# A change to a kernel

A Trainium2 kernel in Tile. Each change is traced through the code before it is run; then its result is given, and at the end why.

## The inputs

From the reference program:

~~~python
D_MODEL = 1024
BATCH = 1
SEQ = 1024
DEPTH = 1
N_META = 16
POOL_WIDTH = D_MODEL // 2
POOL_WINDOWS = (2, 4, 8, 16)
POOL_GROUP = POOL_WIDTH // len(POOL_WINDOWS)
N_HEADS = 8
HEAD_DIM = 64
ATTN_WIDTH = N_HEADS * HEAD_DIM
Q_BLOCK = 128
RMS_EPS = 1e-6
IN_SIZES = (POOL_WIDTH, POOL_WIDTH, ATTN_WIDTH, ATTN_WIDTH, ATTN_WIDTH, ATTN_WIDTH, N_HEADS, D_MODEL, D_MODEL)
N_IN = 2 * POOL_WIDTH + 4 * ATTN_WIDTH + N_HEADS + 2 * D_MODEL
kernel_name = "gated_pool_forgetting_attn_hybrid"
_drawn_inputs = setup_inputs
def setup_inputs(seed: int = 0) -> dict:
    key = jax.random.key(seed)
    ks = jax.random.split(key, 12)
    f0 = sum(IN_SIZES[:6])
    x = jax.random.normal(ks[0], (BATCH, SEQ, D_MODEL), jnp.float32)
    meta_tokens = jax.random.normal(ks[1], (N_META, D_MODEL), jnp.float32)
    norm_g = 1.0 + 0.02 * jax.random.normal(ks[2], (DEPTH, D_MODEL), jnp.float32)
    w_in = jax.random.normal(ks[3], (DEPTH, D_MODEL, N_IN), jnp.float32) * D_MODEL ** -0.5
    w_in = w_in.at[:, :, f0:f0 + N_HEADS].multiply(0.1)
    b_forget = (jnp.linspace(1.0, 6.0, N_HEADS, dtype=jnp.float32)[None, :]
                + 0.1 * jax.random.normal(ks[4], (DEPTH, N_HEADS), jnp.float32))
    pool_w = jax.random.normal(ks[5], (DEPTH, len(POOL_WINDOWS), POOL_GROUP, POOL_GROUP), jnp.float32) * POOL_GROUP ** -0.5
    pool_scale = 1.0 + 0.1 * jax.random.normal(ks[6], (DEPTH, POOL_WIDTH), jnp.float32)
    w_up_pool = jax.random.normal(ks[7], (DEPTH, POOL_WIDTH, D_MODEL), jnp.float32) * POOL_WIDTH ** -0.5
    w_up_attn = jax.random.normal(ks[8], (DEPTH, ATTN_WIDTH, D_MODEL), jnp.float32) * ATTN_WIDTH ** -0.5
    w_out = jax.random.normal(ks[9], (DEPTH, D_MODEL, D_MODEL), jnp.float32) * D_MODEL ** -0.5
    final_norm_g = 1.0 + 0.02 * jax.random.normal(ks[10], (D_MODEL,), jnp.float32)
    return {"x": x, "meta_tokens": meta_tokens, "norm_g": norm_g, "w_in": w_in,
            "b_forget": b_forget, "pool_w": pool_w, "pool_scale": pool_scale,
            "w_up_pool": w_up_pool, "w_up_attn": w_up_attn, "w_out": w_out,
            "final_norm_g": final_norm_g}
def setup_inputs(seed=0):
    import zlib
    import numpy as np
    out = dict(_drawn_inputs(seed))
    spreads = {}
    factors = {'meta_tokens': 5.035, 'norm_g': 6.331, 'final_norm_g': 2.922}
    for name, (base, spread) in spreads.items():
        noise = np.random.default_rng([zlib.crc32(name.encode()), seed]).standard_normal(out[name].shape)
        drawn = base * np.exp(spread * noise) if base else spread * noise
        out[name] = __import__('jax').numpy.asarray(drawn.astype(out[name].dtype))
    for name, factor in factors.items():
        out[name] = (out[name] * factor).astype(out[name].dtype)
    return out
~~~

## The kernel

This version passes the check below. Parts that the changes do not touch are left out, as marked.

~~~python
from contextlib import ExitStack
import concourse.bass as bass
import concourse.tile as tile
from concourse import mybir
from concourse._compat import with_exitstack
from concourse.masks import make_identity
F32 = mybir.dt.float32
F32R = mybir.dt.float32r
AF = mybir.ActivationFunctionType
ALU = mybir.AluOpType
AX = mybir.AxisListType
D = 1024
NM = 16
SEQ = 1024
L = NM + SEQ
KO = D // 128
H = 8
EPS = 1e-6
NEG = -1e30
KB = 128
NB = 9
KS = tuple(min(KB * b, L - KB) for b in range(NB))
OWN = L - KB * (NB - 1)
COL_U, COL_Z, COL_Q, COL_K, COL_V, COL_ZA = 0, 512, 1024, 1536, 2048, 2560
COL_F, COL_GP, COL_GA = 3072, 3080, 4104
PIECES = ((0, 384), (384, 768), (768, 1040))
# ... lines 27 to 34 stand in the diff
TAIL = 900.0
FIRST = 2200.0
NPH = 3
LAG = 2
NRC = 2
EVAC = (((0, 1),), ((0,), (1,)))
WARM = (4, 0)
def r32(ap):
    return ap.bitcast(F32)
def mm_ns(n):
    return max(n * 0.4219, 107.0)
@with_exitstack
def tile_hybrid_block(ctx, tc, x, meta, norm_g, w_in, b_forget, pool_w, pool_scale,
# ... lines 48 to 55 left out
    PS = bass.MemoryType.PSUM
# ... lines 57 to 59 left out
    cst = ctx.enter_context(tc.tile_pool(name="cst", bufs=1))
    HX = ExitStack()
    hp = HX.enter_context(tc.tile_pool(name="hp", bufs=1, side="right"))
    fill_up(cst, "lead")
    wp = ctx.enter_context(tc.tile_pool(name="wp", bufs=2))
    gp = ctx.enter_context(tc.tile_pool(name="gp", bufs=13))
    stg = ctx.enter_context(tc.tile_pool(name="stg", bufs=2))
    sm = ctx.enter_context(tc.tile_pool(name="sm", bufs=2))
    fill_up(sm, "rest")
    A = ExitStack()
    ap_ = A.enter_context(tc.tile_pool(name="ap", bufs=1))
# ... lines 71 to 76 stand in the diff
    ctx.enter_context(tc.manual_schedule(engines={mybir.EngineType.PE}))
    ident = at_.tile([128, 128], F32, name="ident")
    make_identity(nc, ident)
    epsp = cst.tile([128, 1], F32, name="epsp")
    nc.vector.memset(epsp, -0.5)
    mask = at_.tile([KB, KB], F32, name="mask")
    nc.vector.memset(mask, 0.0)
    nc.gpsimd.affine_select(out=mask, in_=mask, pattern=[[1, KB]], compare_op=ALU.is_ge, fill=NEG,
                            base=0, channel_multiplier=-1)
    tail = at_.tile([KB, OWN], F32, name="tail")
    nc.vector.memset(tail, 0.0)
    nc.gpsimd.affine_select(out=tail, in_=tail, pattern=[[1, OWN]], compare_op=ALU.is_ge, fill=NEG,
                            base=KB - OWN, channel_multiplier=-1)
    nc.gpsimd.affine_select(out=tail, in_=tail, pattern=[[0, OWN]], compare_op=ALU.is_ge, fill=NEG,
                            base=OWN - KB, channel_multiplier=1)
    own = at_.tile([KB, 1], F32, name="own")
    nc.vector.memset(own, 1.0)
    nc.gpsimd.affine_select(out=own, in_=own, pattern=[[0, 1]], compare_op=ALU.is_ge, fill=0.0,
                            base=OWN - KB, channel_multiplier=1)
    negc = at_.tile([KB, NB, H], F32, name="negc")
# ... lines 97 to 126 left out
    def split_w(srcs, pool=None, tags=("wh", "wl")):
        raw = wp.tile([128, KO, 128], F32, name="raw")
        k0 = 0
        for s in srcs:
            nc.sync.dma_start(raw[:, k0:k0 + s.shape[1], :], s)
            k0 += s.shape[1]
        hi = (pool or wp).tile([128, KO, 128], F32R, name="whi", tag=tags[0])
        lo = (pool or wp).tile([128, KO, 128], F32R, name="wlo", tag=tags[1])
        for k in range(0, KO, 4):
            nc.scalar.activation(hi[:, k:k + 4], raw[:, k:k + 4], AF.Copy)
        for k in range(0, KO, 2):
            ins = nc.gpsimd.tensor_tensor(lo[:, k:k + 2], raw[:, k:k + 2], r32(hi[:, k:k + 2]), op=ALU.subtract)
        los.append(ins)
        return hi, lo
    def w_chunk(col, **kw):
        return split_w([w_in2[:, :, col:col + 128]], **kw)
    def g_mm3(ps, terms):
        seq = [(lh, rh) for lh, ll, rh, rl in terms] + [(lh, rl) for lh, ll, rh, rl in terms] + \
              [(ll, rh) for lh, ll, rh, rl in terms]
        n = ps.shape[-1]
# ... lines 147 to 155 stand in the diff
        for _ in g:
            pass
    gb = [psG.tile([128, 512], F32, name=f"gb{j}") for j in range(2)]
    junk = gp.tile([128, D], F32, name="junk", tag="g")
    def norm_load(i):
        c0 = i * 128
        n = min(128, L - c0)
        xt = ap_.tile([128, D], F32, name="xt", tag="s", bufs=6)
        nc.sync.dma_start(xt[:n], meta if n < 128 else x2[c0:c0 + n, :])
        return xt
# ... lines 166 to 173 left out
    def norm_t(i0, xt, n, parts=(0, 1)):
        c0 = i0 * 128
        if n < 128:
            both = psT.tile([128, KO, n], F32, name="pt")
# ... lines 178 to 185 left out
        for j in parts:
            if (2 * i0 + j) % 3 == 2:
                pt = psG.tile([128, 4, 128], F32, name="pn")
            else:
                pt = psT.tile([128, 4, 128], F32, name="pt")
            for i in range(4):
                nc.tensor.transpose(pt[:, i, :n], xt[:n, (4 * j + i) * 128:(4 * j + i + 1) * 128], ident[:n, :n])
            h_ = hh4[j][:, :, c0:c0 + n]
            nc.scalar.activation(h_, pt[:, :, :n], AF.Copy)
            last = nc.vector.tensor_tensor(hl4[j][:, :, c0:c0 + n], pt[:, :, :n], r32(h_), op=ALU.subtract)
# ... lines 196 to 202 left out
    def alloc_q(p, zero=True):
        for e in range(2):
            QA[p, e] = gp.tile([128, SEQ], F32R, name="qa", tag="g")
            QL[p, e] = gp.tile([128, SEQ], F32R, name="ql", tag="g")
# ... lines 207 to 211 left out
    def keys_of(t0, t1):
        r = [(0, min(t1, SEQ) - t0, t0 + NM)]
        if t1 > SEQ:
            r.append((SEQ - t0, t1 - t0, 0))
        return [(slice(a, b), slice(d, d + b - a)) for a, b, d in r]
    def q_piece(p, w, c0, c1):
        ps = yield from g_proj(w, c0, c1)
# ... lines 219 to 233 left out
    def k_piece(p, w, t0, t1):
        ps = yield from g_proj(w, t0, t1)
        for group in EVAC[p > 0]:
            for e in group:
                a, o = rows(e)
                for c, d in keys_of(t0, t1):
                    nc.scalar.activation(KA[p, e][a, d], ps[a, c], AF.Copy)
            for e in group:
                a, o = rows(e)
                for c, d in keys_of(t0, t1):
                    nc.vector.tensor_tensor(KA[p, e][o, d], ps[a, c], r32(KA[p, e][a, d]), op=ALU.subtract)
    def v_piece(p, w, t0, t1):
        ps = yield from g_proj(w, t0, t1)
        for c, d in keys_of(t0, t1):
            nc.scalar.activation(VT[p][:, d], ps[:, c], AF.Copy)
    def v_alloc(p):
# ... lines 250 to 256 stand in the diff
                nc.tensor.transpose(pt[:, n], VT[p][:, KS[b]:KS[b] + KB], ident)
                n += 1
                yield 109.0
        for e in range(2):
            n = 0
            for b0, b1 in parts:
                pv = pt[:, n:n + b1 - b0]
                n += b1 - b0
                vh = V[p, e][:, b0:b1, e, :]
                nc.scalar.activation(vh, pv[:, :, e, :], AF.Copy)
                nc.vector.tensor_tensor(V[p, e][:, b0:b1, 1 - e, :], pv[:, :, e, :], r32(vh), op=ALU.subtract)
    def f_q(p):
        w = w_chunk(COL_Q + p * 128)
        alloc_q(p)
        for c0, c1 in HALVES:
            yield from q_piece(p, w, c0, c1)
    def f_k(p):
        w = w_chunk(COL_K + p * 128)
        alloc_k(p)
        for c0, c1 in PIECES:
            yield from k_piece(p, w, c0, c1)
    def f_v(p):
# ... lines 279 to 281 left out
        for c0, c1 in PIECES:
            yield from v_piece(p, w, c0, c1)
            if c0:
                yield from v_blocks(p, {384: (1, 3), 768: (3, 6)}[c0])
    spill, stores, evacs = {}, [], []
    def f_raw(key, col):
        w = w_chunk(col)
        dt = dr.tile([128, SEQ], F32, name=f"sp_{key[0]}{key[1]}")
        spill[key] = dt
        for c0, c1 in HALVES:
            ps = yield from g_proj(w, c0, c1)
            st = stg.tile([128, 512], F32, name="st")
            evacs.append(nc.scalar.activation(st, ps, AF.Copy))
            stores.append(nc.sync.dma_start(dt[:, c0:c1], st))
    def f_u(g):
# ... lines 297 to 299 left out
        for c0, c1 in PIECES:
            ps = yield from g_proj(w, c0, c1)
# ... lines 302 to 305 left out
            stores.append(last)
    class Fill:
        def __init__(self):
            self.must, self.free, self.debt, self.now, self.cur, self.last = [], [], 0.0, 0, None, None
        def add(self, name, g, gate=0, apart=False):
            self.must.append((name, g, gate, apart))
        def add_free(self, g):
            self.free.append(("free", g, 0, False))
        def _step(self):
            if self.cur is None:
                m = self.must[0] if self.must else None
                if m and m[2] <= self.now and not (m[3] and self.last != "free" and self.free):
                    self.cur = self.must.pop(0)
                elif self.free:
                    self.cur = self.free.pop(0)
# ... lines 321 to 327 left out
        def pull(self, ns):
            self.debt += ns
            while self.debt > 0:
# ... lines 331 to 335 left out
        def until(self, *names):
            while any(m[0] in names for m in self.must) or (self.cur is not None and self.cur[0] in names):
                assert self._step() is not None
            self.debt = min(self.debt, 0.0)
        def drain(self):
            while self._step() is not None:
                pass
    F = Fill()
    SM = ExitStack()
    SM.enter_context(tc.manual_schedule())
# ... lines 346 to 359 left out
    def load_raw(col, pool=None, tag="raw", parts=1):
        raw = (pool or wp).tile([128, KO, 128], F32, name="raw", tag=tag)
        for k in range(0, KO, KO // parts):
            nc.sync.dma_start(raw[:, k:k + KO // parts], w_in2[:, k:k + KO // parts, col:col + 128])
        return raw
    def split_hi(raw, pool, tag):
        hi = pool.tile([128, KO, 128], F32R, name="whi", tag=tag)
        nc.scalar.activation(hi, raw, AF.Copy)
        return hi
    def split_lo(raw, hi, pool, tag):
        lo = pool.tile([128, KO, 128], F32R, name="wlo", tag=tag)
        nc.gpsimd.tensor_tensor(lo, raw, r32(hi), op=ALU.subtract)
# ... lines 372 to 384 left out
    wq = [wp.tile([128, KO, 128], F32R, name=n, tag=t) for n, t in (("whi", "wh"), ("wlo", "wl"))]
# ... lines 386 to 392 left out
    hk_ = split_hi(rk, wp, "wh")
    wk = split_lo(rk, hk_, wp, "wl")
# ... lines 395 to 398 left out
    for t0, t1 in ((0, 256), (256, 512), (512, 768), (768, L)):
        todo += [("q", t0, min(t1, SEQ)), ("k", t0, t1), ("v", t0, t1)]
    for n, (kind, t0, t1) in enumerate(todo):
        if n + 4 < 8:
            xts[n + 4] = norm_load(n + 4)
        if kind == "q":
            run(q_piece(0, wq, t0, t1))
        elif kind == "k":
            run(k_piece(0, wk, t0, t1))
        else:
            g = v_piece(0, wv, t0, t1)
# ... lines 410 to 421 left out
        if n == 2:
            zero_q(0)
        if n == 4:
            wf = at_.tile([128, KO, H], F32, name="wf", bufs=1)
            nc.sync.dma_start(wf, w_in2[:, :, COL_F:COL_F + H])
        if n == 8:
            wfs = at_.tile([128, KO, 2 * H], F32R, name="wfs", bufs=1)
            nc.vector.tensor_copy(wfs[:, :, :H], wf)
            nc.vector.tensor_tensor(wfs[:, :, H:], wf, r32(wfs[:, :, :H]), op=ALU.subtract)
# ... lines 431 to 436 stand in the diff
    nc.sync.dma_start(psc, pool_scale[0].rearrange("(g c) -> c g", c=128))
    SM.close()
    def gates():
        fT = gp.tile([16, L], F32, name="fT", tag="g")
        tri = gp.tile([KB, 2, KB], F32, name="tri", tag="g")
        nc.gpsimd.memset(tri, 1.0)
        nc.gpsimd.affine_select(out=tri[:, 0, :], in_=tri[:, 0, :], pattern=[[1, KB]], compare_op=ALU.is_ge,
                                fill=0.0, base=0, channel_multiplier=-1)
        for t0, t1 in PIECES:
            ps = pj.tile([128, 512], F32, name="pj")
            for i in range(2 * KO):
                nc.tensor.matmul(ps[:16, :t1 - t0], wfs[:, i % KO, :], (hh if i < KO else hl)[i % KO][:, t0:t1],
                                 start=(i == 0), stop=(i == 2 * KO - 1))
            for c, d in keys_of(t0, t1):
                nc.vector.tensor_copy(fT[:, d], ps[:16, c])
        F.pull(LATENCY)
        pt = psT.tile([128, 512], F32, name="pt")
        for b in range(NB):
            nc.tensor.transpose(pt[:, b * 16:(b + 1) * 16], fT[:, KS[b]:KS[b] + KB], ident[:16, :16])
        fz = sm.tile([KB, 384], F32, name="fz", bufs=1)
        z, lf, u, d, one = [fz[:, n * NB * H:(n + 1) * NB * H].rearrange("p (b h) -> p b h", h=H) for n in range(5)]
        car = at_.tile([KB, NB, H], F32, name="car", bufs=1)
        pv = pt[:, :NB * 16].rearrange("p (b j h) -> p b j h", j=2, h=H)
        bb = bfb[:, None, :].to_broadcast([KB, NB, H])
# ... lines 461 to 477 left out
        F.pull(8 * LATENCY)
        pc = psT.tile([128, 512], F32, name="pt")
        lff = lf.rearrange("p b h -> p (b h)")
        nc.tensor.matmul(pc[:KB, :NB * H], tri[:, 0, :], lff, start=True, stop=True)
        nc.tensor.matmul(pc[:KB, 128:128 + NB * H], tri[:, 1, :], lff, start=True, stop=True)
        nc.vector.memset(car[:, 0, :], 0.0)
        for b in range(1, NB):
            nc.vector.tensor_tensor(car[:, b, :], car[:, b - 1, :], pc[:KB, 128 + (b - 1) * H:128 + b * H], op=ALU.add)
        nc.vector.tensor_tensor(negc, car, pc[:KB, :NB * H].rearrange("p (b h) -> p b h", h=H), op=ALU.add)
        F.pull(LATENCY)
    pw = wp.tile([128, KO, 128], F32, name="raw")[:, :4]
# ... lines 489 to 495 left out
    for p in range(4):
        for n in ("y", "y2"):
            spill[n, p] = dr.tile([128, SEQ], F32, name=f"sp_{n}{p}")
# ... lines 499 to 503 left out
    for j in range(4, 8):
        spill["ga", j] = dr.tile([128, SEQ], F32, name=f"sp_ga{j}")
# ... lines 506 to 510 left out
    def rows_of(t):
        return t.rearrange("(k p) c -> p k c", p=128)
# ... lines 513 to 517 left out
    def add(dst, src):
        d, r = [t.rearrange("r c -> (r c)").rearrange("(p m) -> p m", m=2048) for t in (dst, src)]
        behind(nc.gpsimd.dma_start(d, r, accum_op=ALU.add, max_dma_last_dim=8192), trs[-1])
    trs = []
    def put_h(n):
        put(rows_of(HS[n]), hblock(hh4, n))
        put(rows_of(HS["l" + n]), hblock(hl4, n))
# ... lines 525 to 561 left out
    def gsrc(n, q):
        if n in (2, 3, 5, 6):
            return GSRC[n][:, {"a": 0, "b": 256, "g": 512}[q]:][:, :256]
        return GSRC[n][1] if q == "g" else GSRC[n][0][:, 256 * (q == "b"):][:, :256]
    HSRC = [None, None, HS["B"], HS["A"], HS["C"], HS["X"], HS["22"]]
    class Unit:
        def __init__(self, p, e, half):
            self.p, self.e, self.half = p, e, half
            self.q0 = 512 * half
            self.t0 = NM + self.q0
            self.nb = 5 if half == 0 else NB
            self.kb = [KB] * self.nb
            self.c0 = [max(0, b * KB - self.t0) for b in range(self.nb)]
            self.S, self.P = [], {}
# ... lines 576 to 586 stand in the diff
            ka, qa, ql = KA[p, e], QA[p, e], QL[p, e]
            d1 = max(0, min(512, b * KB + KB - t0))
            own_keys = b == NB - 1
            if b == 0:
                self.m = psT.tile([KB, 512], F32, name="pt")
            m = self.m
            if b % 2 == 0:
# ... lines 594 to 600 stand in the diff
            nb_ = negc[:kb, b, h:h + 1]
            f0 = max(d1, c0)
            if d1 > c0:
                j = t0 + c0 - b * KB
                mk = tail if own_keys else mask[:, j:j + d1 - c0]
                nc.vector.scalar_tensor_tensor(s[:kb, c0:d1], ps[:kb, c0:d1], nb_, mk, op0=ALU.add, op1=ALU.add)
            if f0 < 512:
                nc.scalar.activation(s[:kb, f0:], ps[:kb, f0:], AF.Identity, bias=nb_)
            S0 = self.S[0]
            if b == 0:
                nc.scalar.activation(m, S0, AF.Copy)
            else:
                nc.vector.tensor_tensor(m[:kb, c0:], m[:kb, c0:], s[:kb, c0:], op=ALU.max)
        def maxes(self, extra=0.0, hook=None):
            F.pull(LM1 + extra)
            mt = ap_.tile([KB, 512], F32, name="mt")
# ... lines 617 to 628 left out
            self.pm = psT.tile([128, 512], F32, name="pt")
            nc.vector.transpose(self.pm, mx[:, :, None].to_broadcast([128, 16, 32]))
            F.pull(LM2)
        def soft(self, b):
            kb, c0 = self.kb[b], self.c0[b]
            s = self.S[b]
            if b == 0:
                self.po = psO.tile([128, 512], F32, name="po")
                self.acc = ap_.tile([KB, 512], F32, name="acc", bufs=2)
            nc.vector.tensor_tensor(s[:kb, c0:], s[:kb, c0:], self.pm[:kb, c0:], op=ALU.subtract)
            exps.append(nc.scalar.activation(s[:kb, c0:], s[:kb, c0:], AF.Exp))
            ph = ap_.tile([128, 512], F32R, name="ph", bufs=NPH)
            pl = ap_.tile([128, 512], F32R, name="pl", bufs=NPH)
            nc.scalar.activation(ph[:kb, c0:], s[:kb, c0:], AF.Copy)
            dves.append(nc.vector.tensor_tensor(pl[:kb, c0:], s[:kb, c0:], r32(ph[:kb, c0:]), op=ALU.subtract))
            self.P[b] = (ph, pl)
            acc, S0 = self.acc, self.S[0]
            if b == 1:
                if c0:
                    nc.gpsimd.tensor_copy(acc[:, :c0], S0[:, :c0])
                accs.append(nc.gpsimd.tensor_tensor(acc[:, c0:], S0[:, c0:], s[:, c0:], op=ALU.add))
            elif b > 1:
                accs.append(nc.gpsimd.tensor_tensor(acc[:kb, c0:], acc[:kb, c0:], s[:kb, c0:], op=ALU.add))
            if b >= LAG:
                self.av(b - LAG)
        def av(self, b):
            kb, c0 = self.kb[b], self.c0[b]
            v = V[self.p, self.e][:kb, b].rearrange("p j d -> p (j d)")
            for i, r in enumerate(self.P.pop(b)):
# ... lines 658 to 671 left out
    def merged(a, c):
        out_ = []
        for lst in (a, c):
            tot = sum(s[0] for s in lst) or 1
            acc = 0.0
            for s in lst:
                out_.append(((acc + 0.5 * s[0]) / tot, s))
                acc += s[0]
        for _, (w, dve, pe, f) in sorted(out_, key=lambda t: t[0]):
            f()
            F.pull(max(0.0, PACE * dve - pe))
    cols = {"gp": COL_GP, "ga": COL_GA, "za": COL_ZA, "zp": COL_Z}
    raws = [(n, j) for n, c in (("gp", 8), ("ga", 4)) for j in range(c)]
    for g in (3, 2, 1, 0):
        F.add_free(f_u(g))
    for key in raws:
        F.add_free(f_raw(key, cols[key[0]] + 128 * key[1]))
# ... lines 689 to 695 stand in the diff
    gates()
    run(v_blocks(0, (6, 9), (0, 1)))
    def sums_at(i, tr):
        trs.append(tr)
        sums_of(i)
        if i % 4 == 1 and i > 1:
            add_y(i // 4 - 1)
    units = [Unit(p, e, half) for p in range(4) for e in range(2) for half in range(2)]
    merged(list(units[0].a_steps()), [])
    units[0].maxes(FIRST)
    for i, u in enumerate(units):
        nxt = units[i + 1] if i + 1 < 16 else None
        F.now = i
        if nxt is not None and nxt.p != u.p:
            F.until(f"q{nxt.p}", f"k{nxt.p}")
        merged(list(nxt.a_steps()) if nxt else [], list(u.c_steps()))
        for b in range(u.nb - LAG, u.nb):
            F.pull(TAIL)
            u.av(b)
        if i == 1:
            after(nc.scalar.activation(pwh, pw, AF.Copy), exps[-1])
            nc.gpsimd.tensor_tensor(pwl, pw, r32(pwh), op=ALU.subtract)
# ... lines 718 to 724 stand in the diff
        if i == 14:
            g_w0 = [[gp.tile([128, 2, 512], F32R, name="gw0", tag="g") for _ in range(2)] for _ in range(2)]
            for k in range(2):
                after(nc.scalar.activation(g_w0[0][k], g_raw0[k], AF.Copy), exps[-1])
                for c in range(0, 2):
                    for h0 in (0, 256):
                        after(nc.gpsimd.tensor_tensor(g_w0[1][k][:, c, h0:h0 + 256], g_raw0[k][:, c, h0:h0 + 256],
                                                      r32(g_w0[0][k][:, c, h0:h0 + 256]), op=ALU.subtract), accs[-1])
        if nxt is not None and nxt.p != u.p:
            F.until(f"v{nxt.p}")
            pair_fill(nxt.p + 1)
    F.drain()
    last_dve = dves[-1]
    A.close()
    P_.close()
    bp = ctx.enter_context(tc.tile_pool(name="bp", bufs=1, reuse_waits="tile"))
    p8 = ctx.enter_context(tc.tile_pool(name="p8", bufs=3, space=PS, reuse_waits="tile"))
    def btile(name, dt=F32, tag="b"):
# ... lines 743 to 749 stand in the diff
        yh = hq.tile([128, SEQ], F32R, name="yh", tag="w")
        yl = hq.tile([128, SEQ], F32R, name="yl", tag="w")
        plh, pll = chains[g][1:]
        for c0, c1 in HALVES:
            ps = p8.tile([128, 512], F32, name="pj")
            run(g_mm3(ps, [(pwh[:, g], pwl[:, g], plh[:, c0:c1], pll[:, c0:c1])]))
            nc.vector.scalar_tensor_tensor(zp[g][:, c0:c1], ps, psc[:, g:g + 1], zp[g][:, c0:c1],
                                           op0=ALU.mult, op1=ALU.mult)
            nc.scalar.activation(yh[:, c0:c1], zp[g][:, c0:c1], AF.Copy)
            if g > 1:
                pool_tt(yl[:, c0:c1], zp[g][:, c0:c1], r32(yh[:, c0:c1]), ALU.subtract)
            else:
                nc.vector.tensor_tensor(yl[:, c0:c1], zp[g][:, c0:c1], r32(yh[:, c0:c1]), op=ALU.subtract)
        ypl[g] = (yh, yl)
    def attn_in(p):
        y = gp.tile([128, SEQ], F32, name="y", tag="g")
        nc.sync.dma_start(y, spill["y", p])
        Y[p] = y
    RC = {}
    def rc_in(p):
        RC[p] = rc = gp.tile([128, SEQ], F32, name="rc", tag="g")
        for e in range(2):
            rw = recs.rearrange("(h c) r -> h (c r)", h=H)[4 * e + p:4 * e + p + 1]
            nc.sync.dma_start(rc[rows(e)[0]], rw.to_broadcast([64, SEQ]))
    def attn_norm(p):
        nc.vector.tensor_tensor(Y[p], Y[p], RC[p], op=ALU.mult)
    def attn_out(p):
        nc.vector.tensor_tensor(Y[p], Y[p], za[p], op=ALU.mult)
        yh = hq.tile([128, SEQ], F32R, name="yah", tag="h")
        yl = hq.tile([128, SEQ], F32R, name="yal", tag="h")
        nc.scalar.activation(yh, Y[p], AF.Copy)
        nc.vector.tensor_tensor(yl, Y[p], r32(yh), op=ALU.subtract)
        ya.append((yh, yl))
    def pool_chain(g):
# ... lines 784 to 789 left out
        while step < win:
# ... lines 791 to 797 left out
            yield
        nc.vector.scalar_tensor_tensor(u[:, NM:], s[:, NM:], 1.0 / win, u[:, NM:], op0=ALU.mult, op1=ALU.subtract)
        chains[g] = [u]
        yield
    def pool_split(g):
        u = chains[g][0]
        plh, pll = [gp.tile([128, SEQ], F32R, name=n, tag="g") for n in ("plh", "pll")]
        nc.scalar.activation(plh, u[:, NM:], AF.Copy)
        nc.vector.tensor_tensor(pll, u[:, NM:], r32(plh), op=ALU.subtract)
        chains[g] += [plh, pll]
# ... lines 808 to 811 left out
    def acc_in(k):
        nc.sync.dma_start(zp[k % 2].rearrange("p (u c) -> p u c", u=2), accd[:, 2 * k:2 * k + 2])
    def acc_sum(k):
        at = zp[2 + k % 2]
        sall = XE[1][:, 0, :256].rearrange("p (u j) -> p u j", j=16)
        nc.vector.transpose(at, zp[k % 2])
        nc.vector.tensor_reduce(sall[:, 2 * k:2 * k + 2].rearrange("p u j -> p (u j)"),
                                at.rearrange("p (j b) -> p j b", b=32), axis=AX.X, op=ALU.add)
        if k + 2 < 8:
            acc_in(k + 2)
        if k == 7:
            nc.sync.dma_start(sums.rearrange("u p j -> p u j"), sall)
    def sums_in():
        for p in range(4):
            nc.sync.dma_start(lall[32 * p:32 * p + 32],
                              sums[4 * p:4 * p + 4].rearrange("u (a r) j -> r u a j", r=32))
    def sums_out():
        nc.vector.tensor_reduce(rall.rearrange("p (u j) -> p u j", u=4), lall.rearrange("p u a j -> p u j a"),
                                axis=AX.X, op=ALU.add)
        nc.vector.reciprocal(rall, rall)
        nc.vector.transpose(fin[:, 320:], rall)
        nc.sync.dma_start(recs.rearrange("(b p) r -> p b r", p=128), rect)
    chains, ya, zp, za = {}, [], {}, {}
# ... lines 835 to 843 stand in the diff
            nc.sync.dma_start(raw_h[n][k], rows_of(HSRC[n])[:, 2 * k:2 * k + 2])
    def w_split(e):
        n, i = e
        raw = raw_w[n, "aabbgg"[i]][:, :, 128 * (i % 2):][:, :, :128]
        op = bp.tile([128, 2, 4, 128], F32R, name="gw", tag="y", bufs=6)
        op_w[e] = op
        nc.scalar.activation(op[:, 0], raw, AF.Copy)
        if splits[0] % 3 == 2:
            nc.vector.tensor_tensor(op[:, 1], raw, r32(op[:, 0]), op=ALU.subtract)
        else:
            for k in (0, 2):
                nc.gpsimd.tensor_tensor(op[:, 1, k:k + 2], raw[:, k:k + 2], r32(op[:, 0, k:k + 2]), op=ALU.subtract)
        splits[0] += 1
    splits = [0]
    def h_split(n):
        op_h[n] = [[hq.tile([128, 2, 512], F32R, name="gh", tag="h") for _ in range(2)] for _ in range(2)]
        hi, lo = op_h[n]
        for k in range(2):
            nc.scalar.activation(hi[k], raw_h[n][k], AF.Copy, scale=-1.0 if n == 2 else 1.0)
        for k in range(2):
            if n == 2:
                nc.vector.scalar_tensor_tensor(lo[k], raw_h[n][k], -1.0, r32(hi[k]), op0=ALU.mult, op1=ALU.subtract)
            else:
                nc.vector.tensor_tensor(lo[k], raw_h[n][k], r32(hi[k]), op=ALU.subtract)
    def stat(n, i, p, k):
# ... lines 869 to 875 stand in the diff
    onto, banks = {}, [0]
    def g_prod(e):
        n, i = e
        if i < 4 and n in (0, 2, 5, 6):
            ps = ga_[i]
        else:
            ps = gb_[banks[0] % 4]
            banks[0] += 1
        onto[e] = ps
        m, fresh = 0, i > 3 or n not in (2, 5, 6)
        for p, q in ((0, 0), (0, 1), (1, 0)):
            for k in range(4):
                nc.tensor.matmul(ps, stat(n, i, p, k), op_h[n][q][k // 2][:, k % 2],
                                 start=fresh and m == 0, stop=m == 11, skip_group_check=True)
                m += 1
    def keep(dst, ps):
        evacs.append(nc.scalar.activation(dst, ps, AF.Copy))
    def silu(z, ps, scale=1.0):
# ... lines 894 to 900 stand in the diff
        while later:
            nc.sync.dma_start(*later.pop(0))
    def stage():
        return stg.tile([128, 512], F32, name="st")
    def evict(e):
        n, i = e
        ps = onto[e]
        if i < 4:
            if n == 0:
                keep(za[i][:, T0_], ps)
            elif n == 1:
                plus_(za[i][:, T0_], ps)
            elif n == 2:
                keep(zp[i][:, T0_], ps)
            elif n == 3:
                keep(zp[i][:, T1_], ps)
# ... lines 917 to 926 stand in the diff
        x, r = [t[:, i - 4] for t in XE]
        if n == 0:
            keep(x, ps)
        elif n in (1, 6):
            st = stage()
            plus_(st, ps, x)
            g_store(i, T0_ if n == 1 else T1_, st)
        elif n == 2:
            plus_(x, ps)
        elif n == 3:
            keep(r, ps)
        elif n == 4:
# ... lines 939 to 941 left out
            g_store(i + 2, T0_, st)
        else:
            plus_(x, ps)
            pool_tt(r, r, x, ALU.add)
            g_store(i + 2, T1_, r)
    for i in range(4):
        za[i], zp[i] = btile("za"), btile("zp")
    XE = [bp.tile([128, 2, 512], F32, name=n, tag="xe", bufs=2) for n in ("gx", "ge")]
    U = {}
    def u_in(g):
# ... lines 952 to 962 stand in the diff
    M2 = ExitStack()
    M2.enter_context(tc.manual_schedule())
    halves = {}
    def split_next(e):
# ... lines 967 to 981 stand in the diff
    c2_, c1_ = pool_chain(2), pool_chain(1)
    hq = None
    before = {
# ... lines 985 to 1018 stand in the diff
        split_next(e)
    for x, e in enumerate(order[:38]):
        if x == 0:
            g_prod(order[0])
            g_prod(order[1])
        if 4 <= x + AH < 42:
            split_next(order[x + AH])
        if x + 2 < 38:
# ... lines 1027 to 1032 stand in the diff
            g_flush()
        for f in extra.get(e, ()):
            f()
    G, gt, muls = {}, {}, []
    def up_weights(j, a):
        raw = wp.tile([128, 4, 128], F32, name="rawu", tag="raw")
        nc.sync.dma_start(raw, (wup_p, wup_a)[a][:, :, j * 128:(j + 1) * 128])
        wh = wp.tile([128, 4, 128], F32R, name="whu", tag="wh")
        wl = wp.tile([128, 4, 128], F32R, name="wlu", tag="wl")
        last = nc.scalar.activation(wh, raw, AF.Copy)
        nc.vector.tensor_tensor(wl, raw, r32(wh), op=ALU.subtract)
# ... lines 1044 to 1048 left out
    def up(j, a, ws, sg_, prev=None):
# ... lines 1050 to 1054 left out
            after(ins, prev)
        if a:
            G[j] = gp.tile([128, SEQ], F32, name="G", tag="g")
        for c0, c1 in HALVES:
            ps = bank()
            run(g_mm3(ps, [(wh[:, k, :], wl[:, k, :], y[k][0][:, c0:c1], y[k][1][:, c0:c1])
                           for k in ((0, 1, 2, 3) if a else (3, 2, 1, 0))]))
            muls.append(nc.vector.tensor_tensor(sg_[:, c0:c1], ps, sg_[:, c0:c1], op=ALU.mult))
            if a:
                nc.vector.tensor_tensor(G[j][:, c0:c1], sg_[:, c0:c1], gt[j][:, c0:c1], op=ALU.add)
# ... lines 1065 to 1070 stand in the diff
        g_prod((6, i))
        evict((6, i + 1) if n else (6, 5))
        if n < 2:
            rows_[n, 0] = gate_row(n, 0)
    g_flush()
    evict((6, 0))
    ws[1, 0] = up_weights(1, 0)
    M2.close()
    W = {}
    T_ = (slice(0, 512), slice(512, 1024))
    WSRC = [WB["11"], WB["21"], TD[2], TD[1], TD[3], WB["22"], TD[4]]
    def w_load(n, h):
        tag, bufs = ("xe", 2) if (2 * n + h) % 8 > 5 else ("y", 6)
# ... lines 1084 to 1087 left out
    def operand(tag):
        return [[hq.tile([128, 2, 512], F32R, name="op" + tag, tag=tag) for _ in range(2)] for _ in range(2)]
# ... lines 1090 to 1114 left out
    for n, s in enumerate(steps):
# ... lines 1116 to 1119 left out
        up(*s, ws.pop(s), rows_.pop(s), nxt)
# ... lines 1121 to 1133 left out
                    split_op(opA, k, side(G, k, "11"))
                    split_op(opB, k, wk(0, k))
            if j == 5:
                s_second(0)
            if 4 < j < 7:
                s_second(j - 4)
    fgb = gp.tile([128, D], F32, name="fgb", tag="g")
    nc.scalar.dma_start(fgb, bass.AP(tensor=final_g.tensor, offset=final_g.offset, ap=[[0, 128], [1, D]]))
    xr = {}
    for r in (0, 4, 1, 5, 2, 6, 3, 7):
# ... lines 1144 to 1150 stand in the diff
        n = 0
        for p, q in ((0, 0), (0, 1), (1, 0)):
            for k in range(4):
                nc.tensor.matmul(ps, pick(A_, k, p)[:, i * 128:(i + 1) * 128], pick(B_, k, q)[:, c0:c1],
                                 start=start and n == 0, stop=n == 11, skip_group_check=True)
                n += 1
    def plus(r, c0, ps):
        part = xr[r][:, c0:c0 + ps.shape[-1]]
        if c0 < 512:
            return part, nc.vector.tensor_tensor(part, ps, part, op=ALU.add)
        return part, nc.vector.tensor_tensor(part, part, ps, op=ALU.subtract)
    def gain(r, c0, c1, eng):
        tt(xr[r][:, c0:c1], xr[r][:, c0:c1], fgb[:, c0:c1], ALU.mult, eng)
    def arrive(r, c0, ps):
        part, add = plus(r, c0, ps)
# ... lines 1166 to 1172 left out
        marks.append((add, nc.scalar.activation(sq[:, :ps.shape[-1]], part, AF.Square, scale=D ** -0.5,
# ... lines 1174 to 1179 left out
    def store(r, c):
        o, t = wp.tile([128, D], F32, name="o", tag=("wh", "wl")[r % 2]), tots[r]
# ... lines 1182 to 1209 left out
        ps = ba if n in (0, 2, 4, 6) else bb_
# ... lines 1211 to 1241 left out
def kernel(**inputs):
# ... lines 1243 to 1249 left out
    for name in _INS:
        a = _np.ascontiguousarray(inputs[name])
        arrays[f"in_{name}_dram"] = a
        args.append(nc.dram_tensor(f"in_{name}_dram", a.shape, _mybir.dt.from_np(a.dtype), kind="ExternalInput").ap())
    for i, (shape, dtype) in enumerate(_OUTS):
        dt = _mybir.dt.from_np(_np.dtype(dtype))
        args.append(nc.dram_tensor(f"out_{i}_dram", shape, dt, kind="ExternalOutput").ap())
# ... lines 1257 to 1261 left out
~~~

## The check

Each version is built for the chip and then run in the instruction-level simulator with its race detector on. The run must end, and the outputs must be finite and agree with the reference within bounds. A version can fail by a data race, a semaphore race, a deadlock, NaN or inf, wrong values, a read of memory that it has not written, or a refusal by the build. The simulator fills memory that was never written with NaN and refuses most reads of bytes that still belong to an earlier tile. Tile gives a tile its slot at its first write; tiles of one tag take their slots in the order in which the code first writes them, while other ready work may be reordered; a deadlock over slots is found when the kernel is built.

## Change 1, to the kernel above

~~~diff
--- before.py
+++ after.py
@@ -27,8 +27,8 @@
 HROW = 1088
 PADS = {"lead": 32, "rest": 0}
 HALVES = ((0, 512), (512, 1024))
-PJ, PT = 3, 2
-PACE = 1.0
+PJ, PT = 2, 2
+PACE = 1.05
 LATENCY = 1800.0
 LAT2 = 1600.0
 LM1, LM2 = 1400.0, 1800.0
@@ -71,6 +71,7 @@
     at_ = A.enter_context(tc.tile_pool(name="at", bufs=1))
     dr = ctx.enter_context(tc.tile_pool(name="dr", bufs=1, space=bass.MemoryType.DRAM))
     pj = ctx.enter_context(tc.tile_pool(name="pj", bufs=PJ, space=PS))
+    pk = ctx.enter_context(tc.tile_pool(name="pk", bufs=1, space=PS))
     psT = ctx.enter_context(tc.tile_pool(name="psT", bufs=PT, space=PS))
     G_, P_ = ExitStack(), ExitStack()
     psG = G_.enter_context(tc.tile_pool(name="psG", bufs=1, space=PS))
@@ -147,9 +148,17 @@
         for i, (a, b) in enumerate(seq):
             nc.tensor.matmul(ps, a, b, start=(i == 0), stop=(i == len(seq) - 1))
             yield mm_ns(n)
+    turn, spare = [0], [True]
+    def third(pool, name):
+        turn[0] += 1
+        if turn[0] % 3 == 0:
+            return pk.tile([128, 512], F32, name="pj")
+        return pool.tile([128, 512], F32, name=name)
+    def fill_bank():
+        return third(pj, "pj") if spare[0] else pj.tile([128, 512], F32, name="pj")
     def g_proj(w, t0, t1):
         wh, wl = w
-        ps = pj.tile([128, 512], F32, name="pj")[:, :t1 - t0]
+        ps = fill_bank()[:, :t1 - t0]
         yield from g_mm3(ps, [(wh[:, k, :], wl[:, k, :], hh[k][:, t0:t1], hl[k][:, t0:t1]) for k in range(KO)])
         return ps
     def run(g):
@@ -250,7 +259,7 @@
         for e in range(2):
             V[p, e] = ap_.tile([KB, NB, 2, 64], F32R, name="V", bufs=3)
     def v_blocks(p, *parts):
-        pt = pj.tile([128, 4, 2, 64], F32, name="pj")
+        pt = fill_bank().rearrange("p (n e d) -> p n e d", e=2, d=64)
         n = 0
         for b0, b1 in parts:
             for b in range(b0, b1):
@@ -431,6 +440,7 @@
         if n in (4, 7, 10):
             run(v_blocks(0, (max(1, 2 * (n // 3) - 2), 2 * (n // 3))))
     G_.close()
+    spare[0] = False
     psS = P_.enter_context(tc.tile_pool(name="psS", bufs=2, space=PS, reuse_waits="tile"))
     psO = P_.enter_context(tc.tile_pool(name="psO", bufs=1, space=PS, reuse_waits="tile"))
     nc.sync.dma_start(bfb, bass.AP(tensor=b_forget.tensor, offset=b_forget.offset, ap=[[0, 128], [1, H]]))
@@ -576,11 +586,11 @@
         def a_steps(self):
             for b in range(self.nb):
                 w = 512 - self.c0[b]
-                yield w, 1.05 * w + 165 + 300 * (b * KB + KB > self.t0), 2 * mm_ns(w), (lambda b=b: self.qk(b))
+                yield w, 0.8 * w + 110 + 250 * (b * KB + KB > self.t0), 2 * mm_ns(w), (lambda b=b: self.qk(b))
         def c_steps(self):
             for b in range(self.nb):
                 w = 512 - self.c0[b]
-                yield w, 2.6 * w + 376, 2 * mm_ns(w), (lambda b=b: self.soft(b))
+                yield w, 2.8 * w + 390, 2 * mm_ns(w), (lambda b=b: self.soft(b))
         def qk(self, b):
             p, e, q0, t0, kb, c0 = self.p, self.e, self.q0, self.t0, self.kb[b], self.c0[b]
             h = 2 * p + e
@@ -594,7 +604,7 @@
                 self.st = ap_.tile([KB, 2, 512], F32, name="S", tag="s", bufs=6)
             s = self.st[:, b % 2, :]
             self.S.append(s)
-            ps = psS.tile([128, 512], F32, name="ps")
+            ps = third(psS, "ps")
             k0 = KS[b]
             nc.tensor.matmul(ps[:kb, c0:], ka[:, k0:k0 + kb], qa[:, q0 + c0:q0 + 512], start=True, stop=False)
             nc.tensor.matmul(ps[:kb, c0:], ka[:, k0:k0 + kb], ql[:, q0 + c0:q0 + 512], start=False, stop=True)
@@ -689,7 +699,7 @@
     def pair_fill(p):
         if p < 4:
             F.add(f"q{p}", f_q(p))
-            F.add(f"k{p}", f_k(p))
+            F.add(f"k{p}", f_k(p), apart=True)
             F.add(f"v{p}", f_v(p), 4 * p - 2)
             F.add(f"v{p}", v_blocks(p, (6, 9), (0, 1)), 4 * p - 2, apart=True)
     pair_fill(1)
@@ -718,7 +728,7 @@
         if nxt is not None:
             nxt.maxes(hook=lambda tr: sums_at(i, tr))
         u.finish()
-        if i == 13:
+        if i == 12:
             g_raw0 = [gp.tile([128, 2, 512], F32, name="graw", tag="g") for _ in range(2)]
             for k in range(2):
                 put(g_raw0[k], rows_of(GSRC[0][0])[:, 2 * k:2 * k + 2])
@@ -743,7 +753,7 @@
         return bp.tile([128, SEQ], dt, name=name, tag=tag, bufs=8)
     def bank():
         cnt[0] += 1
-        return (pj if cnt[0] % 2 else p8).tile([128, 512], F32, name="pj")
+        return ((pj, p8, pj, p8, pk, p8)[cnt[0] % 6]).tile([128, 512], F32, name="pj")
     cnt = [0]
     ypl = {}
     def pool_mm(g):
@@ -835,9 +845,13 @@
     raw_h, op_h, op_w, raw_w = {}, {}, {}, {}
     for n in range(2):
         op_h[n] = [[d[n][:, 2 * k:2 * k + 2, :512] for k in range(2)] for d in (hh4, hl4)]
-    def pair_in(n, q):
-        raw_w[n, q] = wp.tile([128, 4, 256], F32, name="graw", tag="raw")
-        nc.sync.dma_start(raw_w[n, q], rows_of(gsrc(n, q)))
+    room, homes = ["raw", "raw"], {}
+    def pairs_in():
+        while pairs and room:
+            e = pairs.pop(0)
+            homes[e] = tag = room.pop(0)
+            raw_w[e] = (wp if tag == "raw" else hq).tile([128, 4, 256], F32, name="graw", tag=tag)
+            nc.sync.dma_start(raw_w[e], rows_of(gsrc(*e)))
     def h_in(n):
         raw_h[n] = [wp.tile([128, 2, 512], F32, name="hraw", tag=t) for t in ("wh", "wl")]
         for k in range(2):
@@ -869,7 +883,7 @@
         if n == 0 and i < 4:
             return g_w0[p][k // 2][:, k % 2, i * 128:(i + 1) * 128]
         return op_w[n, i][:, p, k]
-    ga_ = [pool.tile([128, 512], F32, name=n) for pool, n in ((pj, "pj"), (pj, "pj"), (pj, "pj"), (psT, "pt"))]
+    ga_ = [pool.tile([128, 512], F32, name=n) for pool, n in ((pj, "pj"), (pj, "pj"), (pk, "pj"), (psT, "pt"))]
     gb_ = [pool.tile([128, 512], F32, name=n) for pool, n in ((p8, "pj"), (p8, "pj"), (p8, "pj"), (psT, "pt"))]
     T0_, T1_ = slice(0, 512), slice(512, 1024)
     order = [(n, i) for n in range(7) for i in {5: (3, 2, 1, 0, 4, 5), 6: (4, 5, 3, 2, 1, 0)}.get(n, range(6))]
@@ -894,7 +908,14 @@
         evacs.append(nc.scalar.activation(z, ps, AF.Silu, scale=scale))
     def plus_(dst, ps, a=None):
         return nc.vector.tensor_tensor(dst, ps, dst if a is None else a, op=ALU.add)
-    later = []
+    later, due, clock = [], [], [0]
+    def defer(k, f):
+        due.append((clock[0] + k, f))
+    def run_due(x):
+        clock[0] = x
+        for d in [d for d in due if d[0] <= x]:
+            due.remove(d)
+            d[1]()
     def g_store(j, half, src):
         later.append((spill["ga", j][:, half], src))
     def g_flush():
@@ -917,10 +938,10 @@
             elif n == 4:
                 plus_(zp[i][:, T0_], ps)
                 pool_tt(zp[i][:, T0_], zp[i][:, T0_], zp[i][:, T1_], ALU.add)
-                silu(zp[i][:, T0_], zp[i][:, T0_], -1.0)
+                defer(3, lambda: silu(zp[i][:, T0_], zp[i][:, T0_], -1.0))
             elif n == 5:
                 plus_(zp[i][:, T1_], ps)
-                silu(zp[i][:, T1_], zp[i][:, T1_], -1.0)
+                defer(1, lambda: silu(zp[i][:, T1_], zp[i][:, T1_], -1.0))
             else:
                 silu(za[i][:, T1_], ps)
             return
@@ -952,11 +973,10 @@
         U[g] = gp.tile([128, L], F32, name="u", tag="g")
         nc.sync.dma_start(U[g], spill["u", g])
     pairs = [(0, "g")] + [(n, q) for n in range(1, 7) for q in {5: "bag", 6: "gba"}.get(n, "abg")]
-    pair_in(*pairs.pop(0))
+    pairs_in()
     u_in(3)
     acc_in(0)
     acc_in(1)
-    pair_in(*pairs.pop(0))
     h_in(2)
     u_in(2)
     run(pool_chain(3))
@@ -967,15 +987,17 @@
         w_split(e)
         q = e[0], "aabbgg"[e[1]]
         halves[q] = halves.get(q, 0) + 1
-        if halves[q] == 2 and pairs:
-            pair_in(*pairs.pop(0))
+        if halves[q] == 2:
+            room.append(homes[q])
+            pairs_in()
     c0_ = pool_chain(0)
     def open_hq():
         nonlocal hq
         HX.close()
         hq = ctx.enter_context(tc.tile_pool(name="hq", bufs=8, side="right", reuse_waits="tile"))
     def pad_hq():
-        hq.tile([128, SEQ], F32, name="wpad", tag="w")
+        room.extend(("w", "w"))
+        pairs_in()
         hq.tile([128, SEQ], F32, name="pad", bufs=1)
     def steps_of(g):
         return lambda: next(g, None)
@@ -985,34 +1007,38 @@
         (1, 3): [open_hq, lambda: h_split(2), lambda: h_in(4), lambda: pad_hq()],
     }
     extra = {
-        (0, 0): [lambda: acc_sum(0), lambda: u_in(1)],
-        (0, 1): [lambda: acc_sum(1), lambda: h_in(3)],
-        (0, 2): [lambda: acc_sum(2), lambda: u_in(0)],
-        (0, 3): [lambda: acc_sum(3)],
+        (0, 0): [steps_of(c2_), lambda: u_in(1)],
+        (0, 1): [steps_of(c2_), lambda: acc_sum(0), lambda: h_in(3)],
+        (0, 2): [lambda: acc_sum(1), lambda: u_in(0)],
+        (0, 3): [lambda: acc_sum(2)],
+        (0, 4): [lambda: acc_sum(3)],
         (0, 5): [lambda: acc_sum(4)],
         (1, 1): [lambda: acc_sum(5), lambda: attn_in(0)],
-        (1, 4): [lambda: acc_sum(6), lambda: attn_in(1)],
-        (1, 5): [lambda: acc_sum(7), sums_in],
-        (2, 0): [lambda: h_split(3), lambda: h_in(5), lambda: attn_in(2)],
-        (2, 1): [steps_of(c2_), lambda: attn_in(3)],
-        (2, 2): [steps_of(c2_), sums_out],
-        (2, 3): [steps_of(c2_)],
-        (2, 4): [steps_of(c2_)],
-        (2, 5): [steps_of(c1_), lambda: rc_in(0), lambda: rc_in(1)],
-        (3, 0): [steps_of(c1_)],
+        (1, 4): [lambda: acc_sum(6)],
+        (1, 5): [lambda: acc_sum(7), lambda: attn_in(1)],
+        (2, 0): [lambda: h_split(3), lambda: h_in(5), sums_in],
+        (2, 1): [steps_of(c2_), lambda: attn_in(2)],
+        (2, 2): [steps_of(c2_), steps_of(c1_)],
+        (2, 3): [steps_of(c1_), sums_out],
+        (2, 4): [steps_of(c1_), lambda: attn_in(3)],
+        (2, 5): [lambda: rc_in(0), lambda: rc_in(1)],
+        (3, 0): [steps_of(c0_)],
         (3, 1): [lambda: h_split(4), lambda: h_in(6)],
-        (3, 2): [steps_of(c1_), steps_of(c0_)],
-        (3, 3): [steps_of(c0_), lambda: pool_split(3)],
+        (3, 2): [steps_of(c0_)],
+        (3, 3): [lambda: pool_split(3)],
         (3, 4): [lambda: attn_norm(0)],
         (3, 5): [lambda: pool_split(2)],
+        (4, 0): [lambda: attn_norm(1)],
         (4, 1): [lambda: h_split(5)],
+        (4, 2): [lambda: rc_in(2)],
         (4, 3): [lambda: pool_split(1)],
-        (4, 4): [lambda: rc_in(2)],
-        (5, 3): [lambda: h_split(6), lambda: attn_norm(1), lambda: rc_in(3)],
+        (4, 4): [lambda: rc_in(3)],
+        (5, 3): [lambda: h_split(6)],
         (5, 2): [lambda: attn_norm(2)],
-        (5, 1): [lambda: attn_norm(3), lambda: silu(za[0][:, T0_], za[0][:, T0_])],
-        (5, 0): [lambda: pool_split(0), lambda: silu(za[1][:, T0_], za[1][:, T0_])],
-        (5, 4): [lambda: silu(za[2][:, T0_], za[2][:, T0_]), lambda: silu(za[3][:, T0_], za[3][:, T0_])],
+        (5, 1): [lambda: attn_norm(3)],
+        (5, 0): [lambda: pool_split(0), lambda: silu(za[0][:, T0_], za[0][:, T0_])],
+        (5, 4): [lambda: silu(za[1][:, T0_], za[1][:, T0_]), lambda: silu(za[2][:, T0_], za[2][:, T0_])],
+        (6, 4): [lambda: silu(za[3][:, T0_], za[3][:, T0_])],
     }
     AH = 4
     for e in order[4:AH]:
@@ -1027,6 +1053,7 @@
             g_prod(order[x + 2])
         for f in before.get(e, ()):
             f()
+        run_due(x)
         if x:
             evict(order[x - 1])
         if x % 3 == 2:
@@ -1065,6 +1092,7 @@
         if not a:
             gt[j] = sg_
     ws, rows_ = {}, {}
+    run_due(99)
     ws[0, 0] = up_weights(0, 0)
     for n, i in enumerate((3, 2, 1, 0)):
         pool_mm(i)
@@ -1144,7 +1172,7 @@
         xr[r] = btile("xr")
         nc.sync.dma_start(xr[r], x2[r * 128:(r + 1) * 128, :])
     bk = [pool.tile([128, 512], F32, name=n) for pool, n in
-          ((pj, "pj"), (pj, "pj"), (pj, "pj"), (psT, "pt"), (p8, "pj"), (p8, "pj"), (p8, "pj"), (psT, "pt"))]
+          ((pj, "pj"), (pj, "pj"), (pk, "pj"), (psT, "pt"), (p8, "pj"), (p8, "pj"), (p8, "pj"), (psT, "pt"))]
     ba, bb_ = bk[:4], bk[4:]
     sss, tots, cnts, marks = {}, {}, {}, []
     def prod(ps, A_, B_, i, start, c0=0, c1=512):
~~~

### Trace

1. The hunks in order.
- `PJ` goes from 3 to 2 and `PACE` to 1.05.
- New PSUM pool `pk`, bufs=1.
- New `third` and `fill_bank`; `g_proj` takes its bank from `fill_bank`.
- `v_blocks` takes a [128, 512] bank and rearranges it.
- `spare[0] = False` after `G_.close()`.
- `a_steps` and `c_steps` weights change.
- `qk` takes `third(psS, "ps")`.
- `k{p}` gains `apart=True`.
- The `g_raw0` load moves from i == 13 to 12 (tag "g").
- `bank()` cycles pj, p8, pk.
- `pair_in` becomes `pairs_in` with `room` and `homes` (wp "raw", hq "w").
- `ga_[2]` comes from pk.
- New `defer` and `run_due`; two `silu` calls on `zp` are deferred.
- First pair loads merge into one `pairs_in()`.
- `split_next` returns a tag to `room`; `pad_hq` drops `wpad` and adds two "w" homes.
- `extra` is reordered.
- `run_due(x)` in the loop, `run_due(99)` after it.
- `bk[2]` comes from pk.

2. PSUM count. The Trainium skill, "PSUM — Partial Sum Buffer", gives 8 banks of 2 KiB. Before: pj 3 + psT 2 = 5. After: pj 2 + pk 1 + psT 2 = 5. With psS 2 and psO 1, or p8 3, the total stays 8. `ga_`, `gb_` and `bk` take two pj, one pk, three p8 and two psT tiles, within each pool's bufs. `v_blocks` gives 512 / (2·64) = 4 = n, the old shape.

3. Can pk's single slot deadlock? In the prologue every third `fill_bank` tile is pk; `run` completes each piece with its evacuation before the next. After `spare[0] = False`, fillers use pj only, and in the attention phase pk serves only `qk`, whose `ps` is written by two matmuls and read at once by `scalar_tensor_tensor` and `activation`. Fillers advance one generator at a time through `self.cur`. In `gates`, `ps` is copied out before `F.pull`. At most one pj tile is open across a pull, against two slots. In `up`, each `bank()` is read by the `tensor_tensor` straight after its matmuls. No cycle forms here.

4. Deferred `silu`. `order` has 42 entries: n=4 at 24 to 29, n=5 at 30 to 35 as i = 3,2,1,0,4,5, n=6 at 36 to 41. At trip x, `run_due(x)` sets the clock, then `evict(order[x-1])` runs. (4,0) is evicted at x=25, due 28; (4,3) at x=28, due 31. (5,3) is evicted at 31, due 32; (5,0) at 34, due 35. Each lambda binds `i` of its own `evict` call. Does anything touch `zp[i][:, T0_]` in between? The n=5 eviction writes only `T1_`, and `pool_tt` read `T1_` before it. All fire by x=35, ahead of `pool_mm`, so `run_due(99)` finds nothing.

5. `silu(za[i][:, T0_])`. These run at x=33, 34, 34 and 36. The last addition to `za[i][:, T0_]` is at n=1, and the first reader is `attn_out`, after the loop. (6,4) is index 36, inside `order[:38]`; each i gets exactly one.

6. `acc_sum` against `zp` and `XE`. `acc_sum(k)` uses `zp` as scratch and writes `sall = XE[1][:, 0, :256]`. It runs at x=1,2,3,4,5,7,10,11. The first `keep(zp[0][:, T0_], ps)` is (2,0), evicted at x=13. `keep(r, ps)` into `XE[1]` is (3,4) at x=23. `acc_sum(7)` stores `sall`, then `sums_in` at x=12, `sums_out` at 15, `rc_in(0)` at 17. The order holds.

7. Pool chains. `c2_` gets 4 steps, `c1_` 3 and `c0_` 2, as before. `c2_` starts at x=0, after `u_in(2)` in the preamble. `u_in(1)` at 0 precedes `c1_` at 14; `u_in(0)` at 2 precedes `c0_` at 18. `c2_` ends at 14, before `pool_split(2)` at 23; `c1_` at 16 before 27; `c0_` at 20 before 33. The chain's scratch allocation (lines 784 to 797) is left out.

8. `attn_norm(p)` needs `Y[p]` and `RC[p]`. Y arrives at x=7, 11, 13, 16; RC at 17, 17, 26, 28; the norms run at 22, 24, 31, 32. Every read follows its load.

9. `pairs_in` by hand. There are 19 pairs. `pairs_in()` loads (0,g) and (1,a) into "raw". `order[4:4]` is empty; x=0 splits (0,4), x=1 splits (0,5), freeing "raw" for (1,b). x=3 frees (1,a) and loads (1,g); x=5 loads (2,a); x=7 loads (2,b). At x=9 `split_next(order[13])` finishes (2,a) and loads (2,g) before `open_hq`, with tag "raw", so `hq` being None is harmless. `pad_hq` then loads (3,a) and (3,b) into "w". From there four pairs are in flight, each freed in consumption order: n=5 uses b, a, g ("bag") and n=6 uses g, b, a ("gba"). A home is reused only after both halves were split, so "raw" holds at most 2 live tiles against bufs=2, and "w" at most 2 against 8. The last split runs at x=37, before `up_weights` reuses "raw".

10. Space and later users of "w". A raw tile is 4·256·4 = 4096 bytes, the same as `wpad`, 1024·4. The tag size is unchanged. `pool_mm` takes 8 "w" tiles after the loop, and all raw tiles have their last reader by x=37. `raw_w[e]` is keyed (n, q), matching `w_split`. DMA into hq bytes freed by `HX.close()` is covered by `reuse_waits="tile"`.

11. Tag "g", bufs=13. Live at the old x=23: four U, four Y, RC0, RC1, four split tiles minus released U3 and RC0, which reaches about 13, so the passing code sits near the limit. New counts, with U released after its split and RC after its norm: x=21 has U×4, Y×4, RC0, RC1, split 3 = 12, then U3 leaves (11). x=22 drops RC0 (10). x=23 adds two, drops U2 (11). x=24 drops RC1 (10). x=26 adds RC2 (11). x=27 peaks at 13, then 12. x=28 adds RC3 (13). x=31 and 32 drop to 11; x=33 peaks at 13. The old order at x=28 held RC1 and RC2, also 13, then released RC1 before RC3. The peak is equal. Early on, `c2_` scratch sits with `g_w0` (4), U3, U2, U1, U0: well under 13. Whether `fin`, `lall` or chain scratch use "g" lies in lines left out.

12. `g_raw0` at i == 12. Pair 3 is running, so no next pair is being filled; QA, QL, KA for p=2 were released after unit 11. Live are pair 3's tiles plus two. `put` reads `GSRC[0][0]`, whose definition (lines 525 to 561) is left out; whether the kernel writes it before i == 12 cannot be traced.

13. `apart=True` on k. `_step` takes a free generator first when one remains and the last one finished was not free; otherwise k is popped, so `until` still ends. The weights change only how much filler is pulled.

14. Weighing. No printed line gives a fault. The riskiest accesses are the "g" count of 13 at x=27 to 33, closed by `attn_norm(1)` moving to (4,0), and the pk slot, closed by `spare[0] = False`. The unseen definition of `GSRC[0][0]` remains open. The forecast is a pass, with a slot deadlock the most likely alternative.

Verdict before the run: it passes the check (chance of passing: 72 in 100).

### Result

The version passed the check.

## Why change 1 passed

A near version deadlocked:

~~~text
DeadlockException: Deadlock detected!
Tile pll_5893 (needed by I-5895, InstTensorTensor from kernel.py::816) is waiting for a slot of tag 'g' of pool 'gp' (bufs=13); all of that tag's slots are held by plh_5760, plh_5800, plh_5892, pll_5761, pll_5801, rc_5671, rc_5868, u_5275, u_5323, y_5427, y_5527, y_5583, y_5648.
Tile graw_5919 (needed by I-5920, InstDMACopy from kernel.py::854) is waiting for a slot of tag 'raw' of pool 'wp' (bufs=2); all of that tag's slots are held by graw_5745, graw_5875.
If the tiles on a line above must be live at the same time, raise bufs= for their tag or give some of them another tag.
  line 1284, in kernel: with _tile.TileContext(nc) as tc:
~~~

From that version to this one:

~~~diff
--- before.py
+++ after.py
@@ -29,5 +29,5 @@
 HALVES = ((0, 512), (512, 1024))
 PJ, PT = 2, 2
-PACE = 1.08
+PACE = 1.05
 LATENCY = 1800.0
 LAT2 = 1600.0
@@ -1029,8 +1029,9 @@
         (3, 4): [lambda: attn_norm(0)],
         (3, 5): [lambda: pool_split(2)],
+        (4, 0): [lambda: attn_norm(1)],
         (4, 1): [lambda: h_split(5)],
         (4, 2): [lambda: rc_in(2)],
         (4, 3): [lambda: pool_split(1)],
-        (4, 5): [lambda: attn_norm(1), lambda: rc_in(3)],
+        (4, 4): [lambda: rc_in(3)],
         (5, 3): [lambda: h_split(6)],
         (5, 2): [lambda: attn_norm(2)],
~~~

The tightest place is tag "g" of `gp`, `bufs=13`, at `pool_split(1)` on trip (4,3). The rule comes from the code and the message: a tile needs a free slot at its first write, and `pll` needs one while `u` is still held, because `tensor_tensor(pll, u[:, NM:], r32(plh), ...)` is the last reader of `u`.

The near version ran `attn_norm(1)`, the only reader of `RC[1]`, at (4,5), while `rc_in(2)` already ran at (4,2). The message lists three `plh`, two `pll`, two `rc`, two `u` and four `y`: 13, so `pll_5893` was a 14th. The VectorE multiply that frees `RC[1]` is written after the stalled VectorE instruction, and `tc.manual_schedule()` likely keeps it there. The wait of `graw_5919` likely follows, since the splits that free "raw" are written later. The build found the deadlock, so no program existed.

Here `(4, 0): [lambda: attn_norm(1)]` frees `RC[1]` first. At (4,3) the tag holds 2 `u`, 4 `y`, 1 `rc` and 6 split tiles: 13. `U[1]` then leaves, so `rc_in(3)` at (4,4) returns the count to 13. The original kernel loaded `RC[2]` only at (4,4), after that split, which protected it. The chip: not run.

The trace in hindsight. Step 11 decided it: its counts from x=21 to x=33 recount correctly, and step 14 named the closing line. One value in step 11 is false: at the old x=23, "reaches about 13" is 4+4+2+4−2 = 12; the old peak of 13 first comes at x=27. Step 3 rested on left-out lines for the prologue `v_piece`, which is not passed to `run` in the printed code; steps 7, 11 and 12 flagged left-out lines. The message lists no `fin`, `lall` or chain scratch among the "g" holders at (4,3). The pass shows, for the simulator only, no fault from moving the `GSRC[0][0]` read to i == 12.

To carry over. When loads and their last readers are moved between trips of a hand-ordered schedule, count the live tiles of each shared tag trip by trip against `bufs`. Take the count at the write of a new tile, while that instruction's inputs still hold their slots.
